# A change to a kernel

A Trainium2 kernel in raw Bass. Each change is traced through the code before it is run; then its result is given, and at the end why.

## The inputs

From the reference program:

~~~python
D_MODEL = 1024
BATCH = 1
SEQ = 1024
DEPTH = 1
GRID_W = 64
CTX_LEN = 256
N_HEADS = 8
N_KV_HEADS = 2
HEAD_DIM = 64
GROUP = N_HEADS // N_KV_HEADS
ATTN_W = N_HEADS * HEAD_DIM
KV_W = N_KV_HEADS * HEAD_DIM
WINDOW = 128
BLOCK = 128
HYENA_W = D_MODEL // 2
HYENA_ORDER = 2
FILTER_BANDS = 16
FILTER_EMB = 1 + 2 * FILTER_BANDS
FILTER_HIDDEN = 64
DECAY_TARGET = 1e-2
FAST_DECAY_PCT = 0.3
SLOW_DECAY_PCT = 1.5
ROPE_BASE = 10000.0
AXIS_ROT = HEAD_DIM // 2
N_EXPERTS = 16
EC_CAPACITY = 2
D_FF = 2048
N_BRANCHES = 2
EPS = 1e-6
NEG = -1e30
OFF_Q = 3 * HYENA_W
OFF_K = OFF_Q + ATTN_W
OFF_V = OFF_K + KV_W
OFF_G = OFF_V + KV_W
IN_W = OFF_G + N_BRANCHES * D_MODEL
kernel_name = 'hybrid_hyena_swa_ec_dit_layer'
~~~

The reference program's inputs, by name, type and shape:

~~~text
x: float32 [1, 1024, 1024]
c: float32 [1, 1024]
ctx: float32 [1, 256, 1024]
c_ctx: float32 [1024]
ada_w: float32 [1, 1024, 6144]
ada_b: float32 [1, 6144]
norm1: float32 [1, 1024]
norm2: float32 [1, 1024]
w_in: float32 [1, 1024, 4352]
conv_w: float32 [1, 3, 1536]
conv_b: float32 [1, 1536]
filt_w1: float32 [1, 33, 64]
filt_b1: float32 [1, 64]
filt_w2: float32 [1, 64, 64]
filt_b2: float32 [1, 64]
filt_w3: float32 [1, 64, 64]
filt_b3: float32 [1, 64]
filt_freq: float32 [1, 64]
filt_out: float32 [1, 64, 2048]
hyena_bias: float32 [1, 2, 512]
q_norm: float32 [1, 64]
k_norm: float32 [1, 64]
attn_sink: float32 [1, 8]
w_branch_a: float32 [1, 512, 1024]
w_branch_b: float32 [1, 512, 1024]
w_out: float32 [1, 1024, 1024]
router: float32 [1, 1024, 16]
w_gate: float32 [1, 16, 1024, 2048]
w_up: float32 [1, 16, 1024, 2048]
w_down: float32 [1, 16, 2048, 1024]
~~~

## The kernel

This version passes the check below. Parts that the changes do not touch are left out, as marked.

~~~python
from contextlib import ExitStack
import numpy as np
import concourse.bass as bass
from concourse import mybir
P = 128
D = 1024
L = 1024
LC = 256
KD = D // P
NT = L // P
NTC = LC // P
NTA = NT + NTC
# ... lines 13 to 19 left out
NH = 8
NKV = 2
HD = 64
OFF_Q = 3 * HY
OFF_G = OFF_Q + NH * HD + 2 * NKV * HD
# ... lines 25 to 40 left out
NG = NH + NKV
GRP = NH // NKV
# ... lines 43 to 73 left out
def shape_constants():
# ... lines 75 to 92 left out
    sel = np.zeros((NH, GRP, P), f)
# ... lines 94 to 99 left out
    for j in range(GRP):
        for kv in range(NKV):
            sel[NKV * j + kv, j, HD * kv:HD * kv + HD] = 1.0
    return {
        "sel": sel.reshape(NH, -1),
# ... lines 105 to 112 left out
def build(nc, A, out):
    root = ExitStack()
    with root:
        taken = []
        def sem(name):
            taken.append(nc.alloc_semaphore(name=name))
            return taken[-1]
# ... lines 120 to 123 left out
        def scope(stack):
            def sb(name, shape, dt=F32):
                return stack.enter_context(nc.sbuf_tensor(name, shape, dt))
            def ps(name, shape, dt=F32):
                return stack.enter_context(nc.psum_tensor(name, shape, dt))
            return sb, ps
        g = {"nc": nc, "sem": sem, "scope": scope, "A": A, "out": out}
        sb, _ = scope(root)
        g["z_dram"] = nc.dram_tensor("z_dram", [OFF_Q, L], F32).ap()
        g["gate_dram"] = nc.dram_tensor("gate_dram", [2 * D, L], F32).ap()
        g["yb_dram"] = nc.dram_tensor("yb_dram", [NH * HD, L], F32).ap()
        g["mb_dram"] = nc.dram_tensor("mb_dram", [D, L // 2], F32).ap()
        g["xn2_dram"] = nc.dram_tensor("xn2_dram", [L, D], F32).ap()
        g["ident"] = sb("ident", [P, P])
# ... lines 138 to 144 left out
        right, filters = ExitStack(), ExitStack()
        g["hid"] = right.enter_context(nc.sbuf_tensor("hid", [H2, L // 2], F32, side="right"))
        with ExitStack() as s12:
            sb12, _ = scope(s12)
            g["qkv"] = sb12("qkv", [P, NTA, QKV])
            g["sil"] = sb12("sil", [P, 2, KD])
            with ExitStack() as s:
                sbh, _ = scope(s)
                with ExitStack() as below:
                    g["ada"] = scope(below)[0]("ada", [P, 2 * D // 512, KD, 512])
                with ExitStack() as below:
                    g["h_parts"] = scope(below)[0]("h_parts", [P, 2, KD, LA])
                g["h_hi"] = sbh("h_hi", [P, KD, LA], F32R)
                g["h_lo"] = sbh("h_lo", [P, KD, LA], F32R)
                g["masks"] = [sbh(n, [P, P], BF16) for n in ("negI", "m_prev", "m_next")]
                g["nsink"], g["sinks"] = sbh("nsink", [P, NKV, GRP]), sbh("sinks", [P, GRP, NKV])
                with ExitStack() as below:
                    g["k_context"] = scope(below)[0]("k_context", [P, 2, NKV, LC], F32R)
                g["ub"] = sbh("ub", [P, L + 16])
                with ExitStack() as below:
                    g["q_first"] = scope(below)[0]("q_first", [P, NKV, GRP, P], F32R)
                with ExitStack() as below:
                    sbw, _ = scope(below)
                    g["hf"] = sbw("hf", [P, 3, 512])
                    g["rows1"], g["rows2"] = sbw("rows1", [80, P]), sbw("rows2", [56, P])
                with ExitStack() as below:
                    sbw, _ = scope(below)
# ... lines 172 to 177 stand in the diff
                give_back()
                right.enter_context(nc.sbuf_tensor("dft_pad", [P, 8], F32, side="right"))
                with ExitStack() as below:
                    g["tf_lo"] = below.enter_context(nc.sbuf_tensor("dft_lo", [P, TABLES, FC, LQ], F32R, side="right"))
                with ExitStack() as below:
                    g["ti"] = below.enter_context(nc.sbuf_tensor("idft_in", [P, 8, FC, LQ], F32, side="right"))
                g["tf"] = right.enter_context(nc.sbuf_tensor("dft_in", [P, TABLES, FC, LQ], F32, side="right"))
                with ExitStack() as below:
                    g["pm_hi_last"] = below.enter_context(nc.sbuf_tensor("pm_hi_last", [P, NT, 2, HC], F32R, side="right"))
                g["decay"] = filters.enter_context(nc.sbuf_tensor("decay_in", [P, NT, HY], F32, side="right"))
                g["fpm"] = filters.enter_context(nc.sbuf_tensor("fpm", [H2, ORD, 2, HY], F32, side="right"))
                g["y_out"] = filters.enter_context(nc.sbuf_tensor("y_out", [P, 2, 512], F32, side="right"))
                g["y_stored"] = [nc.alloc_semaphore(name=f"y_stored{i}") for i in range(2)]
                zeroth = attention(g)
        with ExitStack() as s:
            sby, _ = scope(s)
            with ExitStack() as below:
                sbw, _ = scope(below)
                g["wo_hi"], g["wo_lo"] = (sbw(n, [P, KD, D], F32R) for n in ("wo_hi", "wo_lo"))
            with ExitStack() as below:
                sbw, _ = scope(below)
                g["ya_r"], g["yb_r"], g["wa_lo"], g["wb_lo"] = (sbw(n, [P, NCH, D], F32R)
                                                                for n in ("ya_parts", "yb_parts", "w_a_lo", "w_b_lo"))
            with ExitStack() as below:
                sbw, _ = scope(below)
                sbw("pm_first_pad", [P, 96])
                g["pm_first"] = sbw("pm_first", [P, NT, 2, HC])
            with ExitStack() as below:
                sbw, _ = scope(below)
                sbw("pm_first_lo_pad", [P, 96])
                g["pm_first_lo"] = sbw("pm_first_lo", [P, NT, 2, HC], F32R)
            g["ya"] = sby("ya", [P, NCH, L])
            with ExitStack() as below:
                sbw, _ = scope(below)
                g["yb"], g["wa"], g["wb"] = (sbw(n, [P, NCH, D]) for n in ("yb_in", "w_a", "w_b"))
            first, then = hyena(g, right, filters)
            with ExitStack() as below:
# ... lines 215 to 217 left out
            with ExitStack() as below:
# ... lines 219 to 221 left out
            with ExitStack() as below:
# ... lines 223 to 225 left out
            g["ring"] = root.enter_context(nc.sbuf_tensor("ring", [P, RAW, 2048], F32, side="right"))
# ... lines 227 to 229 left out
        with ExitStack() as s:
            sbe, _ = scope(s)
# ... lines 232 to 234 left out
            with nc.Block() as block:
                @block.sync
                def _(sp):
# ... lines 238 to 247 left out
                def _(pe):
# ... lines 249 to 258 left out
                def _(act):
# ... lines 260 to 269 left out
                def _(pool):
# ... lines 271 to 275 left out
                def _(dve):
# ... lines 277 to 289 left out
def front(g):
    nc, sem, A = g["nc"], g["sem"], g["A"]
    ident, ones, cols1, cols2, mod = g["ident"], g["ones"], g["cols1"], g["cols2"], g["mod"]
# ... lines 293 to 303 left out
    for i, (u, _, _) in enumerate(groups):
# ... lines 305 to 311 left out
    with ExitStack() as s:
        sb, ps = g["scope"](s)
# ... lines 314 to 322 left out
        with ExitStack() as below:
            sbb, _ = g["scope"](below)
# ... lines 325 to 376 left out
        small_in, sq_ready, ssq_ready = sem("small_in"), sem("sq_ready"), sem("ssq_ready")
# ... lines 378 to 406 left out
        with nc.Block() as block:
            @block.sync
            def _(sp):
# ... lines 410 to 442 left out
                for u in range(UNITS):
                    if u == 2:
                        for t, n in ((cos, "rope_cos"), (sin, "rope_sin")):
                            sp.dma_start(t[:], A[n].rearrange("(t p) d -> p t d", p=P)).then_inc(small_in, 16)
# ... lines 447 to 454 left out
                    if u == 0:
                        for i in range(NG):
                            w_ = A["q_norm"] if i < NH else A["k_norm"]
                            sp.dma_start(wrow[:, i, :], w_[0, :].partition_broadcast(P)).then_inc(small_in, 16)
# ... lines 459 to 466 left out
            def _(pool):
                pool.memset(ident[:], 0.0).then_inc(consts, 1)
                pool.memset(ones[:], 1.0).then_inc(consts, 1)
                pool.wait_ge(consts, 2)
                pool.affine_select(out=ident[:], in_=ident[:], compare_op=ALU.not_equal, fill=1.0, base=0,
# ... lines 472 to 496 left out
            def _(act):
# ... lines 498 to 504 left out
                def high_part(u):
                    act.wait_ge(w_in[u % 2], 16 * (u // 2 + 1))
                    if u == 0:
                        for q in range(KD // 2):
                            k = slice(2 * q, 2 * q + 2)
                            act.activation(w_hi[0][:, k], w[:, 0, k], ACT.Copy).then_inc(w_hi_first, 1)
# ... lines 511 to 513 left out
                    act.activation(w_hi[u % 2][:], w[:, u % 2], ACT.Copy).then_inc(w_hi_ready, 1)
                def evacuate(i):
# ... lines 516 to 518 left out
                    if u < QKV_UNITS:
                        act.activation(qkv[:, c, UW * u:UW * u + UW], src[:, 0:UW], ACT.Copy).then_inc(evacuated, 1)
                    elif u < QKV_UNITS + HY_UNITS:
# ... lines 522 to 524 left out
                        act.activation(ub[:, 1 + 512 * h:513 + 512 * h], src, ACT.Copy).then_inc(evacuated, 1)
# ... lines 526 to 538 left out
                def turned_high(job):
                    act.wait_ge(turned, job + 1)
                    if job == FIRST_Q:
                        act.wait_ge(qn_ready, NTA)
                        for kv in range(NKV):
                            rows = head_rows(kv)
                            ins = act.activation(g["q_first"][rows, kv].rearrange("p j t -> p (j t)"), p_rows[rows, :],
                                                 ACT.Copy)
# ... lines 547 to 550 left out
                    for kv in range(NKV):
                        rows = head_rows(kv)
                        for dst, columns in key_parts(job, h_hi, rows, kv):
                            ins = act.activation(dst, bank_parts(rows)[:, columns], ACT.Copy)
                    ins.then_inc(part_hi, 1)
                    act.wait_ge(part_hi, job + 1)
                    for kv in range(NKV):
                        pairs = zip(key_parts(job, h_hi, head_rows(1 - kv), kv), key_parts(job, h_hi, head_rows(kv), kv))
                        for (dst, _), (src, _) in pairs:
                            ins = act.activation(dst, src.bitcast(F32), ACT.Copy)
# ... lines 561 to 582 left out
                for i, (h, k) in enumerate(GROUPS):
# ... lines 584 to 594 left out
                    act.activation(h_hi[:, k, a:a + n], hf[:, i % 3, :n], ACT.Copy).then_inc(hi_ready, 1)
# ... lines 596 to 627 left out
            def _(dve):
# ... lines 629 to 634 left out
                def weights_low(u):
                    dve.wait_ge(w_hi_ready, u)
                    dve.tensor_tensor(w_lo[u % 2][:], w[:, u % 2], w_hi[u % 2][:].bitcast(F32), ALU.subtract)\
# ... lines 638 to 679 left out
                def first_low(q):
                    dve.wait_ge(w_hi_first, q + 1)
                    k = slice(2 * q, 2 * q + 2)
                    dve.tensor_tensor(w_lo[0][:, k], w[:, 0, k], w_hi[0][:, k].bitcast(F32), ALU.subtract)\
# ... lines 684 to 703 left out
                def low_part(i):
# ... lines 705 to 707 left out
                    dve.tensor_tensor(h_lo[:, k, a:a + n], hf[:, i % 3, :n], h_hi[:, k, a:a + n].bitcast(F32),
                                      ALU.subtract).then_inc(lo_ready, 1)
# ... lines 710 to 741 left out
                def head_squares(i):
                    a = 0 if i < NT else NH
# ... lines 744 to 752 left out
                def norm_heads(p):
# ... lines 754 to 759 left out
                    if i < NT:
                        def pairs(t, spec):
                            return t[:, 0:NH].rearrange(spec, s=NKV, g=GRP)
                        dve.tensor_tensor(pairs(xn, "p (g s) d -> p s g d"), pairs(x, "p (s g) d -> p s g d"),
                                          pairs(r_, "p (s g) d -> p s g d"), ALU.mult)
                    dve.tensor_tensor(xn[:, NH:], x[:, NH:], r_[:, NH:], ALU.mult).then_inc(rope_step, 1)
                    rope_steps += 1
                    dve.wait_ge(rope_step, rope_steps)
                    if i >= NT:
                        dve.tensor_tensor(x[:, NH:], xn[:, NH:], wrow[:, NH:], ALU.mult).then_inc(qn_ready, 1)
# ... lines 770 to 781 left out
                    dve.tensor_tensor(x[:, :, 0:HD:2], rope[0], rope[1], ALU.subtract)
                    dve.tensor_tensor(x[:, :, 1:HD:2], rope[2], rope[3], ALU.add).then_inc(qn_ready, 1)
                def gate_rows():
# ... lines 785 to 793 left out
                    for q in range(4):
# ... lines 795 to 797 left out
                        dve.tensor_tensor(diag[:, q % 2], ident[:].unsqueeze(1).broadcast_to([P, 4, P]),
# ... lines 799 to 803 left out
                def turned_low(job):
                    dve.wait_ge(part_hi, job + 1)
                    for kv in range(NKV):
                        rows = head_rows(kv)
                        if job == FIRST_Q:
                            ins = dve.tensor_tensor(g["q_first"][head_rows(1 - kv), kv].rearrange("p j t -> p (j t)"),
                                                    p_rows[rows, :],
                                                    g["q_first"][rows, kv].rearrange("p j t -> p (j t)").bitcast(F32),
                                                    ALU.subtract)
                            continue
                        for (dst, columns), (high, _) in zip(key_parts(job, h_lo, rows, kv), key_parts(job, h_hi, rows, kv)):
                            ins = dve.tensor_tensor(dst, p_rows[rows, :].rearrange("p (c t) -> p c t", t=P)[:, columns],
                                                    high.bitcast(F32), ALU.subtract)
                    ins.then_inc(part_lo, 1)
                def zero_beside():
                    dve.wait_ge(group_done, first[QKV_UNITS])
                    dve.wait_ge(z_ready, NZ)
                    for kv in range(NKV):
# ... lines 822 to 834 left out
                for u in range(UNITS):
# ... lines 836 to 851 left out
                    if u == QKV_UNITS:
                        dve.wait_ge(small_in, 16 * (NG + 2))
# ... lines 854 to 885 left out
            def _(pe):
# ... lines 887 to 892 left out
                def turn_early(job):
# ... lines 894 to 898 left out
                    if job == FIRST_Q:
                        for j in range(GRP):
                            mm = pe.transpose(p_rows[:, P * j:P * j + P], qkv[:, 0, P * j:P * j + P], ident[:])
                    else:
                        for n, t in enumerate(KEY_TILES[job]):
                            mm = pe.transpose(p_rows[:, P * n:P * n + P], qkv[:, t, HD * NH:HD * NG], ident[:])
# ... lines 905 to 948 left out
                def turn_rows():
                    pe.wait_ge(rows_in, 48)
                    pe.wait_ge(rows2_in, 48)
                    pe.transpose(p_rows[:, 0:64], rows1[0:64], ident[0:64, 0:64])
                    pe.transpose(p_rows[:, 80:136], rows2[:], ident[0:56, 0:56]).then_inc(rows_t, 1)
                def fill(bank, count):
                    for _ in range(count):
                        pe.matmul(p_sec[:, bank, 0:P], ident[:], ident[:], start=True, stop=True)
                def turn_section(s_):
                    pe.wait_ge(section_copied, s_ + 1)
                    for c in range(4 * s_, 4 * s_ + 4):
                        mm = pe.transpose(p_mod[:, 2 * c:2 * c + 2], mod_rows[:, s_, P * (c % 4):P * (c % 4) + P],
                                          ident[0:2, 0:2])
# ... lines 962 to 965 left out
                pe.transpose(p_rows[:, 64:80], rows1[64:80], ident[64:80, 64:80]).then_inc(c_turned, 1)
# ... lines 967 to 986 left out
                def turn_tokens(i):
# ... lines 988 to 992 left out
                    for n, t in enumerate(tiles):
                        mm = pe.transpose(p_x[:, i % 3, P * n:P * n + P], x[:, t, P * k:P * k + P], ident[:])
# ... lines 995 to 1010 left out
                        turn_tokens(i)
                    project(n)
                for i in range(EARLY + 3, len(groups)):
                    project(i)
                    if i == EARLY + 4:
                        pe.wait_ge(sin_ready, 2)
                        pe.matmul(p_f[:], w3, hid[:], start=True, stop=True).then_inc(fz_ready, 1)
def inverse_root(dve, act_root, step, at, v, root, r, tmp, roots=1):
    dve.wait_ge(act_root, roots)
    dve.reciprocal(r, root).then_inc(step, 1)
    dve.wait_ge(step, at + 1)
    dve.tensor_tensor(tmp, r, r, ALU.mult).then_inc(step, 1)
    dve.wait_ge(step, at + 2)
    dve.tensor_tensor(tmp, tmp, v, ALU.mult).then_inc(step, 1)
    dve.wait_ge(step, at + 3)
    dve.tensor_scalar(tmp, tmp, -0.5, 1.5, ALU.mult, ALU.add).then_inc(step, 1)
    dve.wait_ge(step, at + 4)
    dve.tensor_tensor(r, r, tmp, ALU.mult).then_inc(step, 1)
    dve.wait_ge(step, at + 5)
def attention(g):
    nc, sem, A = g["nc"], g["sem"], g["A"]
    ident, qkv = g["ident"], g["qkv"]
    U = NT * NH
    SC = HD ** -0.5
    with ExitStack() as s:
# ... lines 1036 to 1047 stand in the diff
        o_raw = sb("o_raw", [P, 512])
        yb = g["y_out"]
        with ExitStack() as below:
            tf_hi = g["tf_hi"] = g["scope"](below)[0]("dft_hi", [P, TABLES, FC, LQ], F32R)
        fout, fpm = sb("fout", [H2, ORD, 2, HY]), g["fpm"]
# ... lines 1053 to 1059 stand in the diff
        s_done, max_ready, shift_ready, exp_ready = sem("s_done"), sem("max_ready"), sem("shift_ready"), sem("exp_ready")
        w_turned, c_turned, w_copied, c_copied = sem("w_turned"), sem("c_turned"), sem("w_copied"), sem("c_copied")
        pv_done, o_copied, yb_ready = sem("pv_done"), sem("o_copied"), sem("yb_ready")
        es0_ready, es_ready, r_step = sem("es0_ready"), sem("es_ready"), sem("r_step")
        r_turned, r_copied, r_spread = sem("r_turned"), sem("r_copied"), sem("r_spread")
        y_stored = g["y_stored"]
        def blocks(n):
            return list(range(max(0, n - 1), min(NT - 1, n + 1) + 1))
        def first_column(n):
            return 512 - P * len(blocks(n))
        def rows(kv):
            return slice(HD * kv, HD * kv + HD)
        def keys(table, kv, n):
            b = blocks(n)
            return table[:, b[0]:b[-1] + 1, L + P * kv:L + P * kv + P]
        def context(side, kv):
            return g["k_context"][:, side, kv, :]
        def values_bank(n):
            return p_w if n == NT - 1 else p_o
        def store(sp, n):
            sp.wait_ge(yb_ready, n + 1)
            for kv in range(NKV):
                dst = g["yb_dram"][HD * GRP * kv:HD * GRP * (kv + 1), P * n:P * n + P]
                sp.dma_start(dst.rearrange("(j d) t -> d j t", d=HD),
# ... lines 1084 to 1090 stand in the diff
                sp.dma_start(fout[FH * h:FH * h + FH].rearrange("h a b c -> h (a b c)"), A["filt_out"][0])\
                  .then_inc(fout_in, 16)
            sp.dma_start(g["decay"][:].rearrange("p t n -> p (t n)"), A["decay"]).then_inc(early_in, 16)
            sp.dma_start(g["tf"][:].rearrange("p m c n -> p (m c n)"), A["dft"]).then_inc(early_in, 16)
            for n in range(NT - 2):
                store(sp, n)
            sp.wait_ge(early_in, 32)
        def attention_sync_last(sp):
            for n in range(NT - 2, NT):
                store(sp, n)
        def attention_gpsimd(pool):
            pool.wait_ge(fout_in, 32)
            for z, op in ((0, ALU.add), (1, ALU.subtract)):
                pool.tensor_tensor(fpm[:, :, z, :], fout[:, :, 0, :], fout[:, :, 1, :], op).then_inc(fpm_ready, 1)
            pool.wait_ge(fpm_ready, 2)
        def output_copy(act, n):
            act.wait_ge(pv_done, n + 1)
            if n:
                act.wait_ge(yb_ready, n)
            act.activation(o_raw[:], values_bank(n)[:], ACT.Copy).then_inc(o_copied, 1)
        def attention_scalar(act):
            def q_high(n, bank):
                act.wait_ge(qk_turned, n)
                if n >= 4:
                    act.wait_ge(s_done, NH * (n - 2))
                for kv in range(NKV):
                    ins = act.activation(qS[n][rows(kv), kv].rearrange("p j t -> p (j t)"), bank[rows(kv), :],
                                         ACT.Copy)
                ins.then_inc(qk_hi, 1)
            def context_copy(u):
                n, h = divmod(u, NH)
                j, kv = divmod(h, NKV)
                act.wait_ge(c_turned, u + 1)
                if n >= 2 and h == 0:
                    act.wait_ge(pv_done, n - 1)
                act.activation(pT[n % 2][kv][:, 3:5, j, :], p_c[:, 0:LC].rearrange("p (c t) -> p c t", t=P), ACT.Copy)\
                   .then_inc(c_copied, 1)
            def sink_term(n):
                act.wait_ge(es0_ready, n + 1)
                act.activation(es[:, n % 2], es0[:, n % 2], ACT.Exp).then_inc(es_ready, 1)
            def high_table(m):
                if m == 0:
                    act.wait_ge(early_in, 32)
                    act.wait_ge(fpm_ready, 2)
                act.activation(tf_hi[:, m], tf[:, m], ACT.Copy).then_inc(table_high, 1)
# ... lines 1136 to 1141 stand in the diff
                    act.wait_ge(c_turned, u - 2)
                act.activation(probs[:, u % 3, 0:768 - a], p_s[:, u % 2, a:768], ACT.Exp, bias=nm[:, u:u + 1],
                               scale=SC, accum_out=rs[:, u:u + 1]).then_inc(exp_ready, 1)
                if u:
                    context_copy(u - 1)
                if h == 2 and n + 1 < NT:
                    q_high(n + 1, p_q)
                if h == 7:
                    sink_term(n)
                if h == 0 and n >= 2:
                    output_copy(act, n - 2)
                if 2 <= n < 2 + TABLES // 2 and h in (4, 5):
                    high_table(2 * (n - 2) + h - 4)
            context_copy(U - 1)
        def denominators(dve, n):
            dve.wait_ge(es_ready, n + 1)
            dve.wait_ge(exp_ready, NH * (n + 1))
# ... lines 1159 to 1171 stand in the diff
            if n >= 2:
                dve.wait_ge(y_stored[n % 2], 32 * (n // 2))
            dve.tensor_tensor(yb[:, n % 2], o_raw[:], p_o[:], ALU.mult).then_inc(yb_ready, 1)
        def attention_vector(dve):
            def q_low(n, bank):
                dve.wait_ge(qk_hi, n)
                for kv in range(NKV):
                    ins = dve.tensor_tensor(qS[n][rows(1 - kv), kv].rearrange("p j t -> p (j t)"), bank[rows(kv), :],
                                            qS[n][rows(kv), kv].rearrange("p j t -> p (j t)").bitcast(F32),
                                            ALU.subtract)
                ins.then_inc(qk_lo, 1)
            def shift(u):
                n, h = divmod(u, NH)
                j, kv = divmod(h, NKV)
                dve.wait_ge(s_done, u + 1)
                dve.reduce_max(mx[:, u:u + 1], p_s[:, u % 2, first_column(n):768], AX).then_inc(max_ready, 1)
                dve.wait_ge(max_ready, u + 1)
                dve.tensor_scalar(nm[:, u:u + 1], mx[:, u:u + 1], -SC, sinks[:, j, kv:kv + 1], ALU.mult, ALU.min)\
                   .then_inc(shift_ready, 1)
            def window_copy(u):
                n, h = divmod(u, NH)
                j, kv = divmod(h, NKV)
                c = len(blocks(n))
                dve.wait_ge(w_turned, u + 1)
                if n >= 2 and h == 0:
# ... lines 1197 to 1199 left out
            def sink_difference(n):
                if n >= 2:
                    dve.wait_ge(es_ready, n - 1)
                dve.wait_ge(shift_ready, NH * (n + 1))
                dve.tensor_tensor(es0[:, n % 2], nm[:, NH * n:NH * n + NH], sinks[:].rearrange("p j k -> p (j k)"),
                                  ALU.subtract).then_inc(es0_ready, 1)
            def low_table(m):
                dve.wait_ge(table_high, m + 1)
                dve.tensor_tensor(tf_lo[:, m], tf[:, m], tf_hi[:, m].bitcast(F32), ALU.subtract).then_inc(table_low, 1)
            shift(0)
            shift(1)
            for u in range(U):
                n, h = divmod(u, NH)
# ... lines 1213 to 1215 left out
                if h == 2 and n + 1 < NT:
                    q_low(n + 1, p_q)
                if h == 6:
                    sink_difference(n)
                if n >= 2 and h == 0:
                    divide(dve, n - 2)
                if n and h == 1:
                    denominators(dve, n - 1)
                if n and h == 5:
                    turned_copy(dve, n - 1)
                if 3 <= n < 3 + TABLES // 2 and h in (3, 4):
                    low_table(2 * (n - 3) + h - 3)
            dve.wait_ge(table_low, TABLES)
        def values(pe, n, part):
            b = blocks(n)
            tiles = [(i, t) for i, t in enumerate(b)] + [(3, NT), (4, NT + 1)]
            if part >= len(tiles):
                return
            if part == 0:
                pe.wait_ge(w_copied, NH * (n + 1))
                pe.wait_ge(c_copied, NH * (n + 1))
                if 0 < n < NT - 1:
                    pe.wait_ge(yb_ready, n)
            i, t = tiles[part]
            for kv in range(NKV):
                v = HD * (NG + kv)
                mm = pe.matmul(values_bank(n)[HD * kv:HD * kv + HD, :], qkv[:, t, v:v + HD],
                               pT[n % 2][kv][:, i].rearrange("p j t -> p (j t)"),
                               start=part == 0, stop=part == len(tiles) - 1)
# ... lines 1245 to 1260 stand in the diff
                for j in range(GRP):
                    mm = pe.transpose(bank[:, P * j:P * j + P], qkv[:, n, P * j:P * j + P], ident[:])
                mm.then_inc(qk_turned, 1)
            def fill(count):
                for _ in range(count):
                    pe.matmul(p_c[:], ident[:], qkv[:, 0, 0:512], start=True, stop=True)
            def scores(u):
                n, h = divmod(u, NH)
                j, kv = divmod(h, NKV)
                b, a, out = blocks(n), first_column(n), p_s[:, u % 2]
                both = qS[n][:, kv, j, :]
                near = out[:, a:512].rearrange("p (c t) -> p c t", t=P)
                if h == 0 and n:
                    pe.wait_ge(qk_lo, n)
                if u >= 2:
                    pe.wait_ge(exp_ready, u - 1)
                pe.matmul(near, both, keys(h_hi, kv, n), start=True, stop=False)
                pe.matmul(near, both, keys(h_lo, kv, n), start=False, stop=False)
                pe.matmul(out[:, 512:768], both, context(0, kv), start=True, stop=False)
                pe.matmul(out[:, 512:768], both, context(1, kv), start=False, stop=True)
                if b[0] < n:
                    mm = pe.matmul(out[:, a:a + P], negI[:], m_prev[:], start=False, stop=b[-1] == n)
                if b[-1] > n:
                    mm = pe.matmul(out[:, 512 - P:512], negI[:], m_next[:], start=False, stop=True)
                mm.then_inc(s_done, 1)
            def turn_probs(u):
                c = len(blocks(u // NH))
                pe.wait_ge(exp_ready, u + 1)
                if u:
                    pe.wait_ge(w_copied, u)
                for i in range(c):
                    mm = pe.transpose(p_w[:, P * i:P * i + P], probs[:, u % 3, P * i:P * i + P], ident[:])
                mm.then_inc(w_turned, 1)
                if u:
                    pe.wait_ge(c_copied, u)
                for i in range(NTC):
                    at = P * (c + i)
                    mm = pe.transpose(p_c[:, P * i:P * i + P], probs[:, u % 3, at:at + P], ident[:])
                mm.then_inc(c_turned, 1)
# ... lines 1300 to 1306 stand in the diff
                    scores(u + 2)
                turn_probs(u)
                if n >= 2 and h == 0:
                    spread(pe, n - 2)
                if h == 1 and n + 1 < NT:
                    if n:
                        pe.wait_ge(qk_lo, n)
                    if n >= 2:
                        pe.wait_ge(r_copied, n - 1)
                    turn_q(n + 1, p_q)
                if n and h == 5:
                    turn_r(pe, n - 1)
                if n and h >= 2:
                    values(pe, n - 1, h - 2)
        g["attention_tail"] = values, turn_r, spread, output_copy, denominators, turned_copy, divide
        g["attention_sems"] = s_done, exp_ready, c_copied, r_copied, o_copied, yb_ready, table_low, fpm_ready
    return ((attention_sync, attention_sync_last), attention_tensor, attention_scalar, attention_gpsimd,
            attention_vector)
def hyena(g, right, filters):
    with right, ExitStack() as outer:
        sbo, _ = g["scope"](outer)
        sbo("kspec_pad", [P, 96])
        with ExitStack() as below:
            sbb, _ = g["scope"](below)
            sbb("kspec_first", [P, FC, 2, 4, HC])
            g["pm_hi"] = sbb("pm_hi", [P, 2 * ORD - 1, NT, 2, HC], F32R)
        KS = sbo("kspec", [P, 2 * ORD, FC, 2, 4, HC])
        with ExitStack() as below:
            g["tf_again"] = g["scope"](below)[0]("dft_again", [P, 8, FC, LQ])
# ... lines 1336 to 1341 left out
        mm = pe.matmul(out, table[:, h, P * c:P * c + P], x[:, h], start=first and h == 0, stop=last and h == FC - 1)
# ... lines 1343 to 1346 left out
        mm = three(pe, out, hi[:, h, at], lo[:, h, at], x_hi[:, h], x_lo[:, h], first and h == 0, last and h == FC - 1)
    return mm
def spectra(g, KS):
    nc, sem, A = g["nc"], g["sem"], g["A"]
# ... lines 1351 to 1353 left out
    with ExitStack() as s:
        sb, ps = g["scope"](s)
        with ExitStack() as below:
            pm_lo = g["scope"](below)[0]("pm_lo", [P, 2, NT, 2, HC], F32R)
# ... lines 1358 to 1370 left out
        s_done, exp_ready, c_copied, r_copied, o_copied, yb_ready, table_low, fpm_ready = g["attention_sems"]
        U = NT * NH
# ... lines 1373 to 1406 left out
        def spectra_tensor(pe):
# ... lines 1408 to 1450 left out
            for part in range(2):
                values(pe, NT - 1, part)
            turn_r(pe, NT - 1)
            spread(pe, NT - 2)
            for part in range(2, 5):
                values(pe, NT - 1, part)
# ... lines 1457 to 1460 left out
            pe.wait_ge(r_copied, NT)
# ... lines 1462 to 1477 left out
        def spectra_scalar(act):
            def high_part(i, n):
                q = Q[n]
                act.wait_ge(pm_whole, 4 * i + n + 1)
                act.activation(high_at(i)[:, FC * q:FC * q + FC], pm_at(i)[:, FC * q:FC * q + FC], ACT.Copy)\
                   .then_inc(pm_high, 1)
            def even_copy(i, c):
# ... lines 1485 to 1488 left out
                act.activation(cp[:, k % 2].rearrange("p z n -> p (z n)"), pj[:, pair[j], 0], ACT.Copy).then_inc(cp_ready, 1)
# ... lines 1490 to 1506 left out
        def spectra_vector(dve):
# ... lines 1508 to 1528 left out
            def low_part(i, n):
                tiles = slice(FC * Q[n], FC * Q[n] + FC)
                dve.wait_ge(pm_high, 4 * i + n + 1)
                dve.tensor_tensor(pm_lo_at(i)[:, tiles], pm_at(i)[:, tiles], high_at(i)[:, tiles].bitcast(F32),
                                  ALU.subtract).then_inc(pm_ready, 1)
# ... lines 1534 to 1539 left out
            def even(i, c):
# ... lines 1541 to 1546 left out
                dve.tensor_tensor(half[:, k % 2, 1], cp[:, k % 2], other, ALU.subtract).then_inc(freed, 1)
            def both(i, c):
# ... lines 1549 to 1555 left out
                dve.tensor_tensor(k4[:, 1], half[:, k % 2], odd, ALU.subtract).then_inc(freed, 1)
# ... lines 1557 to 1591 left out
def convolve(g, KS):
    nc, sem, A = g["nc"], g["sem"], g["A"]
    ident, ya, tf, ti = g["ident"], g["ya"], g["tf_again"], g["ti"]
    SETS = 2 * ORD
    N = SETS * FC
    with ExitStack() as s:
        sb, ps = g["scope"](s)
# ... lines 1599 to 1674 left out
        def convolve_tensor(pe):
            def turn(i):
                if i >= 2:
                    pe.wait_ge(gated, 2 * (i - 1))
                for par in range(2):
                    for q2 in range(2):
# ... lines 1681 to 1683 left out
                        for h in range(FC):
                            for j in range(2):
                                at = 4 * P * h + 2 * q2 + par
                                to = HC * h + P * j
                                mm = pe.transpose(pj[:, n % 2, to:to + P],
                                                  ya[:, 2 * (i % 2) + j, at:at + 4 * P - 3:4], ident[:])
# ... lines 1690 to 1746 left out
        def branch_copy(act, j):
# ... lines 1748 to 1750 left out
            act.activation(staged[:], p_b[:, j % 2], ACT.Copy).then_inc(branch_read, 1)
            act.wait_ge(branch_read, j + 1)
            act.dma_start(g["mb_dram"][P * j:P * j + P, :], staged[:]).then_inc(branch_stored, 16)
        def convolve_scalar(act):
            def turned(i):
                for par in range(2):
                    for q2 in range(2):
                        n = first_bank("turn", i) + 2 * par + q2
                        act.wait_ge(filled, n + 1)
                        act.activation(ut[:, i % 2, par, q2].rearrange("p h n -> p (h n)"), pj[:, n % 2], ACT.Copy)\
                           .then_inc(emptied, 1)
            def transformed(k):
                for odd in range(2):
                    for bank in range(2):
# ... lines 1765 to 1768 left out
                        act.activation(cp[:, odd, bank], pj[:, n % 2], ACT.Copy).then_inc(emptied, 1)
# ... lines 1770 to 1800 left out
        def convolve_vector(dve):
# ... lines 1802 to 1804 left out
            def spectral(k):
# ... lines 1806 to 1808 left out
                for odd in range(2):
# ... lines 1810 to 1812 left out
                    if odd:
                        dve.tensor_tensor(half[:, 1, 1, 1], one[:, 0], other[:, 0], ALU.subtract).then_inc(step, 1)
                        dve.tensor_tensor(half[:, 1, 1, 0], one[:, 1], other[:, 1], ALU.subtract).then_inc(x_read, 1)
                    else:
                        dve.tensor_tensor(half[:, 0, 1], one, other, ALU.subtract).then_inc(x_read, 1)
# ... lines 1818 to 1824 left out
                dve.tensor_tensor(x4[:, 1], half[:, 0], half[:, 1], ALU.subtract).then_inc(step, 1)
# ... lines 1826 to 1830 left out
                dve.tensor_tensor(wa[:, 0], wa[:, 0], wa[:, 1], ALU.subtract).then_inc(step, 1)
# ... lines 1832 to 1838 left out
                dve.tensor_tensor(uv[:, 1, 0], y[:, 0, 0], y[:, 1, 0], ALU.subtract).then_inc(step, 1)
                dve.tensor_tensor(uv[:, 1, 1, 1], y[:, 0, 1, 0], y[:, 1, 1, 0], ALU.subtract).then_inc(step, 1)
                dve.tensor_tensor(uv[:, 1, 1, 0], y[:, 0, 1, 1], y[:, 1, 1, 1], ALU.subtract).then_inc(step, 1)
# ... lines 1842 to 1846 left out
                dve.tensor_tensor(spec[:, k % 2, 1], uv[:, :, 0], uv[:, :, 1], ALU.subtract).then_inc(spec_ready, 1)
# ... lines 1848 to 1859 left out
def merge(g):
    nc, sem, A = g["nc"], g["sem"], g["A"]
    ident, mod, A2, ring = g["ident"], g["mod"], g["A2"], g["ring"]
# ... lines 1863 to 1868 left out
    with ExitStack() as s:
        sb, ps = g["scope"](s)
        sb("merge_inputs", [P, 3, NCH, D])
        with ExitStack() as below:
            x_parts = g["scope"](below)[0]("x_parts", [P, NCH, 512], F32R)
# ... lines 1874 to 1879 left out
        with ExitStack() as below:
            step_half = g["scope"](below)[0]("step_half", [P, 2, D], BF16)
# ... lines 1882 to 2001 left out
        def merge_tensor(pe):
# ... lines 2003 to 2018 left out
            def spread_row(t):
# ... lines 2020 to 2022 left out
                return pe.transpose(row[:, P * t:P * t + P], first_column(t).broadcast_to([P, P]), ident[:])
# ... lines 2024 to 2029 left out
            def fill(count):
                for _ in range(count):
                    mm = pe.matmul(pj[:, 3, 0, 0:P], ident[:], ident[:], start=True, stop=True)
# ... lines 2033 to 2041 left out
            for kind, t in jobs[2:]:
# ... lines 2043 to 2079 left out
                elif kind in "hi":
# ... lines 2081 to 2085 left out
                    for n in halves:
                        pe.wait_ge(xnew_ready, 2 * t + n + 1)
                        for k in range(4):
                            mm = pe.transpose(pj[:, 2, n, P * k:P * k + P],
                                              x_new[:, t % XB, 512 * n + P * k:512 * n + P * k + P], ident[:])
# ... lines 2091 to 2105 left out
            for t in range(NT // 2):
                mm = pe.transpose(pj[0:AFF, 2, 0, P * t:P * t + P], aff[:, t, :], ident[:])
# ... lines 2108 to 2125 left out
        def merge_scalar_first(act):
# ... lines 2127 to 2129 left out
            for y, y_hi, _, c in early_parts:
                act.activation(y_hi[c], y[:, c, second], ACT.Copy).then_inc(y_high, 1)
        def merge_scalar(act):
            def out_high(k, n):
                act.activation(wo_hi[:, k, half(n)], wo[:, k, half(n)], ACT.Copy).then_inc(wo_high, 1)
            act.wait_ge(b_done, 2 * SPECTRA)
            act.wait_ge(branch_stored, 16 * KD)
            for n, (y, y_hi, _, c) in enumerate(late_parts):
                act.wait_ge(gated, min(7 + n, 8))
                act.activation(y_hi[c], y[:, c, second], ACT.Copy).then_inc(y_high, 1)
            for i in range(M):
                h, j = divmod(i, KD)
                if i < KD:
                    for w, w_hi in ((wa, wa_hi), (wb, wb_hi)):
                        act.activation(w_hi[i], w[:, :, P * i:P * i + P], ACT.Copy).then_inc(w_high, 1)
# ... lines 2145 to 2153 left out
                act.activation(mT_hi[:, j, half(h)], ta[:, i % 2], ACT.Copy).then_inc(mt_hi, 1)
# ... lines 2155 to 2165 left out
            def turned(t, n):
# ... lines 2167 to 2171 left out
                act.activation(h2[:, t % 2, 4 * n:4 * n + 4, :].rearrange("p k m -> p (k m)"), pj[:, 2, n], ACT.Copy)\
# ... lines 2173 to 2193 left out
            act.activation(spare_root[:], ident[:, 0:1], ACT.Sqrt)
# ... lines 2195 to 2201 left out
            act.activation(g["affT"], pj[0:AFF, 2, 0], ACT.Copy).then_inc(aff_copied, 1)
            act.wait_ge(aff_copied, 1)
            act.wait_ge(xn_stored[0], 16 * (NT // 2))
        def merge_gpsimd(pool):
# ... lines 2206 to 2208 left out
            for n in range(2 * KD):
# ... lines 2210 to 2215 left out
                pool.tensor_tensor(w_lo[:, :, column], w[:, :, column], w_hi[j].bitcast(F32), ALU.subtract)\
# ... lines 2217 to 2219 left out
        def merge_vector_first(dve):
            for n, (y, y_hi, y_lo, c) in enumerate(early_parts):
                dve.wait_ge(y_high, n + 1)
                dve.tensor_tensor(y_lo[c], y[:, c, second], y_hi[c].bitcast(F32), ALU.subtract).then_inc(y_low, 1)
        def merge_vector(dve):
            def out_low(k, n):
                dve.wait_ge(wo_high, NO * n + k + 1)
                dve.tensor_tensor(wo_lo[:, k, half(n)], wo[:, k, half(n)], wo_hi[:, k, half(n)].bitcast(F32),
                                  ALU.subtract).then_inc(wo_low, 1)
# ... lines 2229 to 2244 left out
            def merged_low(i):
                h, j = divmod(i, KD)
                dve.wait_ge(mt_hi, i + 1)
                dve.tensor_tensor(mT_lo[:, j, half(h)], ta[:, i % 2], mT_hi[:, j, half(h)].bitcast(F32), ALU.subtract)\
                   .then_inc(mt_lo, 1)
            for n, (y, y_hi, y_lo, c) in enumerate(late_parts):
                dve.wait_ge(y_high, NCH + n + 1)
                dve.tensor_tensor(y_lo[c], y[:, c, second], y_hi[c].bitcast(F32), ALU.subtract).then_inc(y_low, 1)
# ... lines 2253 to 2292 left out
            def exponents(t):
# ... lines 2294 to 2296 left out
                dve.tensor_scalar(lg[:, t], lg[:, t], mxl[:, t:t + 1], None, ALU.subtract).then_inc(sm_step, 1)
# ... lines 2298 to 2357 left out
            for t in range(NT):
                dve.tensor_scalar(chosen[:, t], slots, counts[:, 2, t:t + 1], float(P * (NT - 1 - t)),
                                  ALU.subtract, ALU.is_equal).then_inc(chosen_ready, 1)
# ... lines 2361 to 2366 left out
            for v in range(3):
                dve.wait_ge(parts_step, 3 + 2 * v)
                dve.tensor_copy(gate_parts[:, :, v], first_gates[:, v % 2]).then_inc(parts_step, 1)
                if v < 2:
                    dve.wait_ge(parts_step, 4 + 2 * v)
                    dve.tensor_tensor(first_gates[:, (v + 1) % 2], first_gates[:, v % 2], gate_parts[:, :, v],
                                      ALU.subtract).then_inc(parts_step, 1)
# ... lines 2374 to 2393 left out
def experts(g):
    nc, sem, A = g["nc"], g["sem"], g["A"]
    aff = g["affT"]
    ident, A2, mod, g2row = g["ident"], g["A2"], g["mod"], g["g2row"]
    idx, gate, ring, raw_in = g["idx"], g["gate"], g["ring"], g["raw_in"]
    with ExitStack() as s:
        sb, ps = g["scope"](s)
        r_hi = sb("r_hi", [P, PARTS, 2048], F32R)
        with ExitStack() as below:
            sbb, _ = g["scope"](below)
# ... lines 2404 to 2450 left out
        def experts_gpsimd(pool):
# ... lines 2452 to 2456 left out
            def add(rows, part, at):
                pool.sem_inc(pool_passed, 1)
                pool.indirect_dma_start(out=rows, in_=part, in_offset=None,
# ... lines 2460 to 2476 left out
        def experts_scalar(act):
            def high_part(e, i, before=None):
# ... lines 2479 to 2481 left out
                act.activation(r_hi[:, i % PARTS], ring[:, i % RAW], ACT.Copy).then_inc(hi_ready, 1)
            def turn_x(e, q, n, bank):
# ... lines 2484 to 2490 left out
                act.activation(x_hi[:, 4 * q:4 * q + 4, :], xf[:, q], ACT.Copy).then_inc(turn_hi, 1)
            def body(e, first, last):
                for i in range(EU):
# ... lines 2494 to 2501 left out
                    if i in TURN_AT:
# ... lines 2503 to 2508 left out
                        act.activation(a_hi[:, 4 * q:4 * q + 4, :].rearrange("p k m -> p (k m)"), p_t[:, q % 2],
                                       ACT.Copy).then_inc(turn_hi, 1)
# ... lines 2511 to 2515 left out
        def experts_vector(dve):
            def low_part(e, i):
                dve.wait_ge(hi_ready, EU * e + i + 1 - NATIVE)
                dve.tensor_tensor(r_lo[:, i % PARTS], ring[:, i % RAW], r_hi[:, i % PARTS].bitcast(F32),
                                  ALU.subtract).then_inc(lo_ready, 1)
# ... lines 2521 to 2523 left out
            def turn_x(q, n):
                dve.wait_ge(turn_hi, n + 1)
                dve.tensor_tensor(x_lo[:, 4 * q:4 * q + 4, :], xf[:, q], x_hi[:, 4 * q:4 * q + 4, :].bitcast(F32),
                                  ALU.subtract).then_inc(turn_lo, 1)
# ... lines 2528 to 2531 left out
            def activations_low(e, q):
                dve.wait_ge(turn_hi, turns(e, q))
                dve.tensor_tensor(a_lo[:, 4 * q:4 * q + 4, :].rearrange("p k m -> p (k m)"), p_t[:, q % 2],
                                  a_hi[:, 4 * q:4 * q + 4, :].rearrange("p k m -> p (k m)").bitcast(F32),
                                  ALU.subtract).then_inc(turn_lo, 1)
# ... lines 2537 to 2587 left out
            def merge_lists():
# ... lines 2589 to 2592 left out
                dve.scalar_tensor_tensor(out=apart[:], in0=second[1], scalar=float(L // 2), in1=first[1],
                                         op0=ALU.add, op1=ALU.subtract).then_inc(kept, 1)
# ... lines 2595 to 2623 left out
        def experts_tensor(pe):
            def turn_x(e, q, n, bank):
# ... lines 2626 to 2629 left out
                for k in range(4):
                    mm = pe.transpose(p_t[:, bank, P * k:P * k + P], xe[:, P * (4 * q + k):P * (4 * q + k) + P],
                                      ident[:])
                mm.then_inc(turn, 1)
            def turn_a(e, q, n):
                pe.wait_ge(au_ready, FH2 * e + q // 2 + 1)
                pe.wait_ge(turn_lo, n - 1)
                for k in range(4):
                    mm = pe.transpose(p_t[:, q % 2, P * k:P * k + P], au[:, q % 2, P * k:P * k + P], ident[:])
# ... lines 2639 to 2707 left out
            def turn_lists():
                pe.wait_ge(as_float, 1)
                pe.transpose(p_c[:, 0, 0:AFF], vals[:], ident[0:AFF, 0:AFF])
                pe.transpose(p_c[:, 0, 256:256 + AFF], idx_f[:], ident[0:AFF, 0:AFF]).then_inc(turned, 1)
# ... lines 2712 to 2716 left out
            def fill(count, columns):
                for _ in range(count):
                    pe.matmul(p_y[:, 0:columns], ident[:], ring[:, 0, 0:columns], start=True, stop=True)
# ... lines 2720 to 2742 left out
    A = {n[3:]: nc.dram_tensor(n, a.shape, mybir.dt.from_np(a.dtype), kind="ExternalInput").ap()
         for n, a in arrays.items()}
# ... lines 2745 to 2748 left out
~~~

## The check

Each version is built for the chip and then run in the instruction-level simulator with its race detector on. The run must end, and the outputs must be finite and agree with the reference within bounds. A version can fail by a data race, a semaphore race, a deadlock, NaN or inf, wrong values, a read of memory that it has not written, or a refusal by the build. The simulator fills memory that was never written with NaN and refuses most reads of bytes that still belong to an earlier tile.

## Change 1, to the kernel above

~~~diff
--- before.py
+++ after.py
@@ -172,6 +172,10 @@
                     g["wrow"] = sbw("wrow", [P, NG, HD])
                     g["cos"], g["sin"] = sbw("cos", [P, NT, ROT]), sbw("sin", [P, NT, ROT])
                     g["xn"] = sbw("xn", [P, NG, HD])
+                with ExitStack() as below:
+                    sbw, _ = scope(below)
+                    sbw("first_queries", [P, NKV * GRP * P])
+                    g["spread_parts"] = sbw("sel_parts", [2 * NH, GRP, P], F32R), sbw("r_parts", [P, 2, 2 * NH], F32R)
                 sbh("head_space", [P, 1792])
                 g["g_stored"] = [nc.alloc_semaphore(name=f"g_stored{i}") for i in range(2)]
                 front(g)
@@ -1036,12 +1040,12 @@
         sb, ps = g["scope"](s)
         sinks, (negI, m_prev, m_next) = g["sinks"], g["masks"]
         h_hi, h_lo, parts = g["h_hi"], g["h_lo"], g["h_parts"]
-        sel = sb("sel_in", [NH, GRP, P])
+        sel, sel_r, r_parts = sb("sel_in", [2 * NH, GRP, P]), *g["spread_parts"]
         qS = [g["q_first"]] + [h_hi[:, KD - 3 + (n - 1) % 3, 0:L].rearrange("p (v j t) -> p v j t", v=NKV, j=GRP)
                                for n in range(1, NT)]
         mx, nm, rs = (sb(n, [P, U]) for n in ("mx", "nm", "rs"))
         es0, es, r = (sb(n, [P, 2, NH]) for n in ("es0", "es", "r_sum"))
-        r_t = sb("r_t", [NH, 2, P])
+        r_t = sb("r_t", [2 * NH, 2, P], F32R)
         probs = parts[:, 1, KD - 3:KD, 0:640]
         pT = [[parts[:, b, 0:5, 512 * kv:512 * kv + 512].rearrange("p c (j t) -> p c j t", j=GRP) for kv in range(NKV)]
               for b in range(2)]
@@ -1053,7 +1057,7 @@
         tf, tf_lo = g["tf"], g["tf_lo"]
         p_s = ps("p_s", [P, 2, 1024])
         p_q, p_w, p_c, p_o = (ps(n, [P, 512]) for n in ("p_turned", "p_window", "p_context", "p_o"))
-        small_in = sem("sel_in")
+        small_in, sel_ready = sem("sel_in"), sem("sel_ready")
         fout_in, early_in, fpm_ready = sem("fout_in"), sem("early_in"), sem("fpm_ready")
         table_high, table_low = sem("table_high"), sem("table_low")
         qk_turned, qk_hi, qk_lo = sem("qk_turned"), sem("qk_hi"), sem("qk_lo")
@@ -1084,7 +1088,8 @@
                              yb[HD * kv:HD * kv + HD, n % 2].rearrange("d (j t) -> d j t", j=GRP))\
                   .then_inc(y_stored[n % 2], 16)
         def attention_sync(sp):
-            sp.dma_start(sel[:].rearrange("m j c -> m (j c)"), A["sel"]).then_inc(small_in, 16)
+            for part in range(2):
+                sp.dma_start(sel[NH * part:NH * part + NH].rearrange("m j c -> m (j c)"), A["sel"]).then_inc(small_in, 16)
             for i in range(2):
                 sp.wait_ge(g["g_stored"][i], 16 * G_UNITS)
             for h in range(2):
@@ -1136,6 +1141,9 @@
             for u in range(U):
                 n, h = divmod(u, NH)
                 a = first_column(n)
+                if u == 2:
+                    act.wait_ge(small_in, 32)
+                    act.activation(sel_r[:], sel[:], ACT.Copy).then_inc(sel_ready, 1)
                 act.wait_ge(shift_ready, u + 1)
                 if u >= 3:
                     act.wait_ge(w_turned, u - 2)
@@ -1159,13 +1167,18 @@
             if n >= 2:
                 dve.wait_ge(r_turned, n - 1)
             dve.tensor_tensor(r[:, n % 2], rs[:, NH * n:NH * n + NH], es[:, n % 2], ALU.add).then_inc(r_step, 1)
-            dve.wait_ge(r_step, 2 * n + 1)
+            dve.wait_ge(r_step, 4 * n + 1)
             dve.reciprocal(r[:, n % 2], r[:, n % 2]).then_inc(r_step, 1)
+            dve.wait_ge(r_step, 4 * n + 2)
+            high = r_parts[:, n % 2, 0:NH]
+            dve.tensor_copy(high, r[:, n % 2]).then_inc(r_step, 1)
+            dve.wait_ge(r_step, 4 * n + 3)
+            dve.tensor_tensor(r_parts[:, n % 2, NH:2 * NH], r[:, n % 2], high.bitcast(F32), ALU.subtract).then_inc(r_step, 1)
         def turned_copy(dve, n):
             dve.wait_ge(r_turned, n + 1)
             if n >= 2:
                 dve.wait_ge(r_spread, n - 1)
-            dve.tensor_copy(r_t[:, n % 2], p_q[0:NH, 0:P]).then_inc(r_copied, 1)
+            dve.tensor_copy(r_t[:, n % 2], p_q[0:2 * NH, 0:P]).then_inc(r_copied, 1)
         def divide(dve, n):
             dve.wait_ge(r_spread, n + 1)
             dve.wait_ge(o_copied, n + 1)
@@ -1245,16 +1258,18 @@
             if part == len(tiles) - 1:
                 mm.then_inc(pv_done, 1)
         def turn_r(pe, n):
-            pe.wait_ge(r_step, 2 * n + 2)
+            pe.wait_ge(r_step, 4 * n + 4)
             pe.wait_ge(qk_lo, min(n + 2, NT - 1))
             if n:
                 pe.wait_ge(r_copied, n)
-            pe.transpose(p_q[0:NH, 0:P], r[:, n % 2], ident[:]).then_inc(r_turned, 1)
+            pe.transpose(p_q[0:2 * NH, 0:P], r_parts[:, n % 2].bitcast(F32), ident[:]).then_inc(r_turned, 1)
         def spread(pe, n):
             pe.wait_ge(r_copied, n + 1)
             pe.wait_ge(o_copied, n + 1)
+            if n == 0:
+                pe.wait_ge(sel_ready, 1)
             for j in range(GRP):
-                mm = pe.matmul(p_o[:, P * j:P * j + P], sel[:, j, :], r_t[:, n % 2], start=True, stop=True)
+                mm = pe.matmul(p_o[:, P * j:P * j + P], sel_r[:, j, :], r_t[:, n % 2], start=True, stop=True)
             mm.then_inc(r_spread, 1)
         def attention_tensor(pe):
             def turn_q(n, bank):
@@ -1300,7 +1315,6 @@
             scores(0)
             scores(1)
             fill(2)
-            pe.wait_ge(small_in, 16)
             for u in range(U):
                 n, h = divmod(u, NH)
                 if u + 2 < U:
~~~

### Trace

1. The diff, hunk by hunk.
   - Allocation: `first_queries` [P, 1024] as a spacer, then `sel_parts` [16, 4, 128] F32R and `r_parts` [P, 2, 16] F32R, at the base that `head_space` takes next.
   - `attention` buffers: `sel` goes from 8 to 16 partitions; `r_t` goes from 8 to 16 partitions and to F32R.
   - Semaphores: `sel_ready` is new.
   - `attention_sync`: two DMAs load `sel`, 16 each on `small_in`.
   - `attention_scalar`: at u == 2, wait 32, then copy `sel` into `sel_r`.
   - `denominators`, `turned_copy`: `r_step` rises by 4 per n; high and low parts; 16 rows are copied out of `p_q`.
   - `turn_r`, `spread`: wait `4 * n + 4`; transpose 16 columns; an F32R matmul over K = 16.
   - `attention_tensor`: `pe.wait_ge(small_in, 16)` is removed.

2. Where do the new tiles lie? `q_first` [P, NKV, GRP, P] takes 2·4·128·4 = 4096 bytes from base X, just after `ub`. The spacer takes the same 4096. `sel_parts` takes X+4096 to X+6144, and `r_parts` takes 2·16·4 = 128 bytes, up to X+6272. `head_space` is 1792·4 = 7168 bytes from X, so both new tiles are inside it and attention's own `sb` tiles begin above. `sel` and `r_t` keep their bytes per partition, so total space does not grow. `q_first` stops exactly where `sel_parts` starts.

3. Who else used X+4096 to X+6272? `hf` is 3·512·4 = 6144 bytes from X, and `rows1` follows it at X+6144; `sin` and `xn` also share the range. All are used by `front`, whose instructions stand in its own `nc.Block()`. `sel_r` is written by ScalarE at u == 2 of attention, after that block. The gate stores that outlive `front` are marked by `g_stored`; the tiles they read are in left-out lines. None of the tiles printed at X is a gate staging buffer.

4. Does `k_context` reach the new tiles? It is placed at the base of `ub`: 2·2·256·4 = 4096 bytes, against 1040·4 = 4160 for `ub`. It ends before X. `h_parts` covers `h_hi` and `h_lo`, 81920 bytes, lower still; `probs`, `pT` and the later `qS` are views in it.

5. The `sel` load. DMAs to partitions 0..7 and 8..15 each add 16 to `small_in`. The only wait is now 32, the full total of both, so overlap of the two transfers cannot meet it early. They stand ahead of the `g_stored` waits on the sync queue, so ScalarE's wait at u == 2 has a producer that needs nothing from attention.

6. Is `sel_r` ready for PE? `act.activation(sel_r[:], sel[:], ACT.Copy).then_inc(sel_ready, 1)` comes at u = 2. The first `spread` is n = 0, called at u = 16, and it waits `sel_ready` ≥ 1 when `n == 0`. Later calls, the tail's n = 6 and 7 among them, follow on the same PE queue. The removed `small_in` wait guarded `sel`, which PE no longer reads. A cycle? ScalarE at u = 2 waits only on the DMAs, and PE reaches u = 16 long after exp 2 is possible.

7. `r_step` by hand. n = 0: add gives 1, wait 1, reciprocal 2, wait 2, copy 3, wait 3, subtract 4. `turn_r(0)` waits 4. n = 3: the start is 12; waits 13, 14, 15; `turn_r` waits 16. n = 7: 29, 30, 31, and the last wait is 32. The semaphore is not among the exported `attention_sems`, so the tail reaches it only through these same functions. Each dependent VectorE operation has its own wait, which matters because the Trainium skill's VectorE page says that the DRAIN does not make a same-engine read-after-write safe.

8. Reuse of `r_parts[:, n % 2]`. At n = 2, `denominators` first waits `r_turned` ≥ 1, so transpose 0 has finished its read. At n = 7 it waits 6, so transpose 5 is done. That transpose itself waited for `r_step` = 4·5+4, so VectorE's own reads of `r[:, 1]` in the copy and subtract of n = 5 are also ordered before the new add.

9. The transpose: `r_parts[:, n % 2]` is [128, 16], out is `p_q[0:16, 0:P]`, and both it and `ident` are fp32 after the bitcast. Rows 8..15 are new in the output. `p_q` is shared with `turn_q`: `turn_r` waits `qk_lo` min(n+2, 7), so the query bank has been read, and `turn_q(n + 1)` waits `r_copied` n−1. Both guards cover the whole bank, not a row range. No other tile of `attention` is in that bank.

10. `r_t`: the copy from 16 rows waits `r_turned` ≥ n+1 and `r_spread` ≥ n−1 from n = 2. Spread n waits `r_copied` ≥ n+1. Every row of the slot has been written when the matmul reads it.

11. The values. Row m and row 8+m of `sel` both hold `A["sel"]`, so output = high(m) + low(m). `r_parts` keeps high in 0:NH and low in NH:2NH; the transpose puts them at rows 0..7 and 8..15, which match. Head order is unchanged. 1.0 is exact in F32R. Does high lose its remainder? Low is taken against `high.bitcast(F32)`, the stored bits, the same scheme as `h_lo` and `tf_lo`. The one new form is a VectorE `tensor_copy` to F32R; the subtracts elsewhere already write F32R from that engine. The second copy, into `r_t`, re-rounds values that are already in the format.

12. Operand rules: both matmul operands are F32R, K = 16 from partition 0, M = 128, N = 128, one bank of `p_o`, start and stop per column slice with nothing accumulated across calls. VectorE's subtract has two SBUF inputs, both from partition 0. The `*g["spread_parts"]` unpacking yields three names.

13. Could spectra overwrite `sel_parts` or `r_parts` during the tail? With FC = 2, LQ = HC = 256 (their definitions are left out), `kspec` would end near 82304 bytes from the base and `pm_lo` near 115072, while X would be near 117696. Tiles in left-out lines may lie over X+4096. PE issues `turn_r(NT - 1)` and `spread(NT - 2)` among the tail, then waits `r_copied` ≥ NT. The TensorE page states that MATMULs complete in program order, so spectral results evacuated after the last spread would follow its read of `sel_r`. The exact tiles and the place of the last `spread` are left out, so this remains the open exposure.

14. Weighing: addresses, counts, partition rows and reuse guards all agree, and no fault is found in the printed lines. The riskiest new access is PE's read of `sel_r` and `r_parts` in the old `head_space`; `sel_ready` and `r_step` ≥ 4n+4 close its read-after-write, `r_turned` its reuse, while overlap with unseen spectra tiles carries the residual risk, followed by the semaphore count. The forecast is that the version passes.

Verdict before the run: it passes the check (chance of passing: 81 in 100).

### Result

The version passed the check. It also gave the right result on a Trainium2 chip.

## Why change 1 passed

A near version deadlocked:

~~~text
DeadlockException: Deadlock detected!
simulate(): machine quiescent with 26 timeline(s) still parked — deadlock:
  core 0 I-3909: parked on SemWait { wait: SyncWait { sync_type: semaphore, id: 124, ant_name: Some("yb_ready"), wait_mode: sem_ge_imm, wait_value: Some(1), wait_reg: None }, receive_overhead_ns: 0 }
  core 0 I-4323: parked on SemWait { wait: SyncWait { sync_type: semaphore, id: 105, ant_name: Some("sel_ready"), wait_mode: sem_ge_imm, wait_value: Some(1), wait_reg: None }, receive_overhead_ns: 12 }
[cut]
~~~

From that version to this one:

~~~diff
--- before.py
+++ after.py
@@ -1267,4 +1267,6 @@
             pe.wait_ge(r_copied, n + 1)
             pe.wait_ge(o_copied, n + 1)
+            if n == 0:
+                pe.wait_ge(sel_ready, 1)
             for j in range(GRP):
                 mm = pe.matmul(p_o[:, P * j:P * j + P], sel_r[:, j, :], r_t[:, n % 2], start=True, stop=True)
@@ -1314,5 +1316,4 @@
             scores(1)
             fill(2)
-            pe.wait_ge(sel_ready, 1)
             for u in range(U):
                 n, h = divmod(u, NH)
~~~

The easiest place to break is the order between two queues. ScalarE makes `sel_r` only at `if u == 2:`. To get there it must finish u = 1, where `context_copy(0)` runs `act.wait_ge(c_turned, u + 1)`, a wait for 1. That increment comes from PE's `turn_probs(0)`, inside PE's loop.

The near version put `pe.wait_ge(sel_ready, 1)` before that loop. PE then waits for ScalarE's u = 2, while ScalarE waits at u = 1 for PE's u = 0. The message shows a queue parked on `sel_ready` at 1, likely PE. The one parked on `yb_ready` at 1 is likely sync in `store(sp, 0)`, a victim; the ScalarE entry is not among the lines shown.

In this version the wait stands in `spread` under `if n == 0:`, first called at u = 16. By then PE has issued the turns for u = 0 to 16, so ScalarE can pass u = 1 and 2. The wait still precedes the first matmul that reads `sel_r`. The rule comes from the code: a queue issues in order, so a wait must not stand ahead of work that its own producer needs. Before the change PE waited on `small_in`, raised by a DMA that needs nothing from attention, so that place was safe. The simulator and the chip run both passed.

The trace in hindsight. The forecast was right. Step 6 decided it by placing the first `spread` at u = 16 with its `sel_ready` wait, but its account of the cycle is false: "ScalarE at u = 2 waits only on the DMAs". The sel copy's own wait is on `small_in`, yet the queue must first pass `c_turned` ≥ 1 in `context_copy(0)` at u = 1, and the u = 2 iteration also waits for `shift_ready` 3 and `c_turned` 2. That PE dependency is what deadlocked the near version.

Step 13 rested on left-out definitions and left its doubt about spectra tiles over `sel_parts` open; the passing run shows no such fault in the checker. Step 11's doubt about VectorE's copy to F32R is settled by the accepted build and correct output.

To carry over. When a PE wait moves from a DMA semaphore to one raised by ScalarE, list every wait ScalarE passes before that increment, follow each back through its producer's own waits, and check that PE issues every PE instruction in that chain ahead of its new wait.
